# A change to a kernel

A Trainium2 kernel in Tile. Each change is traced through the code before it is run; then its result is given, and at the end why.

## The inputs

From the reference program:

~~~python
D_MODEL = 1024
BATCH = 1
SEQ = 1024
DEPTH = 1
N_META = 16
CHUNK = 128
PAD = CHUNK - N_META
HEAD_DIM = 64
SB_HEADS = 4
SB_W = SB_HEADS * HEAD_DIM
SSD_HEADS = 8
SSD_W = SSD_HEADS * HEAD_DIM
SSD_GROUPS = 2
SSD_STATE = 128
SSD_CONV = 4
SSD_CONV_DIM = SSD_W + 2 * SSD_GROUPS * SSD_STATE
HG_HEADS = 4
HG_DK = 64
HG_DV = 64
HG_W = HG_HEADS * HG_DV
D_MIX = SB_W + SSD_W + HG_W
D_FF = 4 * D_MODEL
EPS = 1e-6
TINY = 1e-30
IN_SIZES = (SB_W, SB_W, SB_W,
            SSD_W, SSD_W, SSD_GROUPS * SSD_STATE, SSD_GROUPS * SSD_STATE, SSD_HEADS,
            HG_HEADS * HG_DK, HG_HEADS * HG_DK, HG_W, HG_W)
D_IN = 3 * SB_W + 2 * SSD_W + 2 * SSD_GROUPS * SSD_STATE + SSD_HEADS + 2 * HG_HEADS * HG_DK + 2 * HG_W
kernel_name = 'hymba_sb_ssd_hgrn2_block'
_first_inputs = setup_inputs
_narrow_inputs = setup_inputs
~~~

The reference program's inputs, by name, type and shape:

~~~text
x: float32 [1, 1024, 1024]
meta_tokens: float32 [16, 1024]
hg_lb_logits: float32 [1, 256]
norm_mix_w: float32 [1, 1024]
w_in: float32 [1, 1024, 3336]
sb_q_norm: float32 [1, 64]
sb_k_norm: float32 [1, 64]
sb_out_norm: float32 [1, 4, 64]
ssd_conv_w: float32 [1, 4, 1024]
ssd_conv_b: float32 [1, 1024]
ssd_dt_bias: float32 [1, 8]
ssd_A_log: float32 [1, 8]
ssd_D: float32 [1, 8]
ssd_norm_w: float32 [1, 2, 256]
hg_out_norm: float32 [1, 4, 64]
w_out: float32 [1, 1024, 1024]
norm_mlp_w: float32 [1, 1024]
w_up: float32 [1, 1024, 4096]
w_down: float32 [1, 4096, 1024]
~~~

## The kernel

This version passes the check below. Parts that the changes do not touch are left out, as marked.

~~~python
from contextlib import ExitStack
import concourse.bass as bass
import concourse.tile as tile
from concourse import mybir
from concourse.masks import make_identity
from concourse._compat import with_exitstack
F32 = mybir.dt.float32
F32R = mybir.dt.float32r
BF16 = mybir.dt.bfloat16
U8 = mybir.dt.uint8
AF = mybir.ActivationFunctionType
ALU = mybir.AluOpType
P = 128
D = 1024
KC = D // P
SEQ = 1024
NT = SEQ // P
NM = 16
L = SEQ + NM
NF = 32
EPS = 1e-6
TINY = 1e-30
NEG = -1e30
C_QK = 0
C_V = 512
C_Z = 768
C_X = 1280
C_DT = 2304
C_Q = 2312
C_F = 2568
C_I = 2824
NV = 264
PIECES = ((0, NM + 2 * P), (NM + 2 * P, 3 * P), (NM + 5 * P, 3 * P))
LEVELS = (1, 2, 4, 8, 16, 32, 64)
MIXK = (0, 1, 6, 7, 2, 3, 4, 5)
TILES = [(0, NM)] + [(NM + i * P, P) for i in range(NT)]
BUFS = dict(g1=4, g2=2, g3=8, wsA=1, wsB=1, k4=4, st=3, a1=1, a2=1, a3=1, a4=1, a5=1, qb=1, f4=1, wT=2,
            igt=1, kt=1, ob=1, cu=3, ca=2, rr=6, ro=2, sm=4)
PBUFS = dict(mf=2, mq=1, pa=2, pb=1, pc=2)
def inner(ap, shape):
    return ap.rearrange("p (n o) -> p n o", o=1).broadcast_to(shape)
def outer(ap, shape):
    return ap.rearrange("p (o n) -> p o n", o=1).broadcast_to(shape)
@with_exitstack
def tile_hybrid_block(
    ctx: ExitStack,
    tc: tile.TileContext,
    x, meta, norm_mix_w, w_in, sb_q_norm, sb_k_norm, sb_out_norm,
    conv_w, conv_b, dt_bias, a_log, ssd_d, ssd_norm_w, hg_out_norm,
    w_out, norm_mlp_w, w_up, w_down, out,
):
    nc = tc.nc
    V, A, G, SY = nc.vector, nc.scalar, nc.gpsimd, nc.sync
    mm, tr = nc.tensor.matmul, nc.tensor.transpose
    pool = ctx.enter_context(tc.tile_pool(name="sb", bufs=1))
    psp = ctx.enter_context(tc.tile_pool(name="psp", bufs=1, space=bass.MemoryType.PSUM))
    drp = ctx.enter_context(tc.tile_pool(name="drp", bufs=1, space=bass.MemoryType.DRAM))
    cnt = [0]
    def sb(shape, tag, dt=F32):
        cnt[0] += 1
        return pool.tile([P] + list(shape), dt, tag=tag, bufs=BUFS[tag], name=f"{tag}_{cnt[0]}")
    def const(shape, name, dt=F32):
        return pool.tile([P] + list(shape), dt, tag=name, bufs=1, name=name)
    def ps(tag):
        cnt[0] += 1
        return psp.tile([P, 512], F32, tag=tag, bufs=PBUFS[tag], name=f"{tag}_{cnt[0]}")
    def dram(shape, name):
        return drp.tile(list(shape), F32, name=name)
# ... lines 69 to 75 left out
    dr_ig = dram([SEQ, 512], "dr_ig")
    dr_o = dram([SEQ, 256], "dr_o")
    dr_g = dram([8, L], "dr_g")
    def split_scaled(src, hi, lo, sc):
        A.activation(hi, src, AF.Identity, scale=sc)
        V.scalar_tensor_tensor(lo, src, sc, hi, ALU.mult, ALU.subtract)
    def rms_r(ss, m, n):
        G.tensor_scalar(ss[:m, :n], ss[:m, :n], 1.0, EPS, ALU.mult, ALU.add)
        G.tensor_tensor(ss[:m, :n], ss[:m, :n], mhalf[:m, :n], op=ALU.pow)
    def rms_tile(tag="rr"):
        return sb([8], tag)
    def queue_after(later, earlier):
        tc.add_manual_dep(later.ins, earlier.ins.name,
                          mybir.DependencyInfo(mybir.DependencyClass.NoSync, mybir.DependencyReason.DATA),
                          reason="issue order")
    def gemm(dst, lhs, rhs, ks=range(KC), after=()):
        ops = [(k, a, b) for k in ks for a, b in ((0, 0), (0, 1), (1, 0))]
        for j, (k, a, b) in enumerate(ops):
            i = mm(dst, lhsT=lhs(k, a), rhs=rhs(k, b), start=(j == 0), stop=(j == len(ops) - 1))
            if after:
                queue_after(i, after[j * len(after) // len(ops)])
    xts, wvs = {}, []
    def load_x(i):
        xt = sb([L + 1], "g3")[:, 0:D]
        SY.dma_start(xt[:TILES[i][1]], meta if i == 0 else xf[(i - 1) * P:i * P, :])
        xts[i] = xt
    def stage_wv(k):
        st = sb([512], "st")
        SY.dma_start(st[:, 0:256], w_in[k * P:(k + 1) * P, C_V:C_V + 256])
        SY.dma_start(st[:, 256:NV], w_in[k * P:(k + 1) * P, C_DT:C_DT + 8])
        wvs.append(st[:, 0:NV])
    rows = sb([512], "a3")
    load_x(1)
# ... lines 109 to 116 left out
    load_x(2)
    ident = const([P], "ident")
    make_identity(nc, ident)
    mhalf = const([8], "mhalf")
    V.memset(mhalf, -0.5)
    nwt = const([3, KC], "nwt")
    pt = ps("pa")
    tr(pt[:, 0:24], rows[0:24, 0:P], ident[0:24, 0:24])
    V.tensor_copy(nwt, pt[:, 0:24].rearrange("p (a k) -> p a k", k=KC))
    identr = const([P], "identr", F32R)
    ident4 = const([512], "ident4", BF16)
    hmask = const([7, 64], "hmask", U8)
    blk1 = const([2], "blk1")
    rowsel = const([P], "rowsel")
    smask = const([P], "smask", F32R)
    wqk = const([64], "wqk")
    dbc = const([3, 8], "dbc")
    cwb = const([8, 5], "cwb")
    def more_constants():
        crow = sb([L], "k4")
        SY.dma_start(crow[0:4, 0:D], conv_w[0])
        SY.dma_start(crow[4:5, 0:D], conv_b)
        wk_ = sb([256], "ob")
        SY.dma_start(wqk, sb_q_norm.broadcast_to([P, 64]))
        SY.dma_start(wk_[:, 0:64], sb_k_norm.broadcast_to([P, 64]))
        for j, src in enumerate((dt_bias, a_log, ssd_d)):
            SY.dma_start(dbc[:, j, :], src.broadcast_to([P, 8]))
        pt = ps("pa")
# ... lines 145 to 153 left out
        G.affine_select(rowsel, rowsel, pattern=[[0, P]], base=-127, channel_multiplier=1,
                        compare_op=ALU.not_equal, fill=1.0)
# ... lines 156 to 160 left out
        hm = sb([7, 64], "a2")
# ... lines 162 to 171 left out
    hT = [[sb([4, L], "g1", F32R) for _ in range(2)] for _ in range(2)]
    def hx(k, a, c0, n):
        return hT[k // 4][a][:, k % 4, c0:c0 + n]
    def in_norm(i):
        col, m = TILES[i]
        xt = xts[i]
        xn = sb([L], "k4")[:, 0:D]
# ... lines 179 to 182 left out
        for q in range(2):
# ... lines 184 to 190 left out
            V.tensor_tensor(lo, src, hi, op=ALU.subtract)
    def gemm_tok(dst, i, w, n0, n1):
        col, m = TILES[i]
        gemm(dst, lambda k, a: hx(k, a, col, m), lambda k, a: w[a][:, k, n0:n1])
# ... lines 195 to 197 left out
    vm = sb([256], "kt")
# ... lines 199 to 216 left out
                vt[j] = sb([L + 1], "g3")[:, 0:D].rearrange("p (a b) -> p a b", b=256)
# ... lines 218 to 222 left out
    def b9(ap):
        return outer(ap, [P, 9, 8])
# ... lines 225 to 230 left out
        A.activation(e, e, AF.Exp, scale=-1.0)
# ... lines 232 to 238 left out
        V.tensor_tensor(er, er, u1, op=ALU.mult)
        V.tensor_tensor(lg, lg, er, op=ALU.subtract)
# ... lines 241 to 246 left out
        gz = sb([L + 1], "g3")
        gs = sb([L + 1], "g3")
# ... lines 249 to 251 left out
            pt = ps("pb")
# ... lines 253 to 265 left out
        cw = sb([L], "k4")
# ... lines 267 to 273 left out
        pt = ps("pb")
        for i, (col, m) in enumerate(TILES):
# ... lines 276 to 279 left out
        pt = ps("pb")
# ... lines 281 to 283 left out
    def load_cols(c0):
        w = [sb([KC, 512], "g2", F32R) for _ in range(2)]
        for k in range(KC):
            st = sb([512], "st")
            SY.dma_start(st, w_in[k * P:(k + 1) * P, c0:c0 + 512])
            split_scaled(st, w[0][:, k, :], w[1][:, k, :], nwt[:, 0, k:k + 1])
        return w
    def load_blk(c0):
        w = sb([KC * NV], "wsA" if nblk[0] % 2 == 0 else "wsB", F32R)
        w = w[:, 0:2 * KC * P].rearrange("p (a k n) -> p a k n", a=2, n=P)
        nblk[0] += 1
        for q in range(2):
            st = sb([512], "st").rearrange("p (k n) -> p k n", n=P)
            SY.dma_start(st, w_in[q * 512:(q + 1) * 512, c0:c0 + P].rearrange("(k p) n -> p k n", p=P))
            for j in range(4):
                k = 4 * q + j
                split_scaled(st[:, j, :], w[:, 0, k, :], w[:, 1, k, :], nwt[:, 0, k:k + 1])
        return w
    def gemm_feat(w, c0, n):
        dst = ps("mf")[:, :n]
        gemm(dst, lambda k, a: w[:, a, k, :], lambda k, a: hx(k, a, c0, n))
        return dst
# ... lines 306 to 316 left out
        a = sb([3 * P], "ca")[:, 0:n]
# ... lines 318 to 323 left out
    dtok = const([8, 2, 2], "dtok")
    def fq_piece(p, wf, wq_, j):
        c0, n = PIECES[j]
        pf = gemm_feat(wf, c0, n)
        fg = sb([3 * P], "ca")[:, 0:n]
        kg = sb([3 * P + 4], "cu")[:, 0:n]
        A.activation(fg, pf, AF.Sigmoid)
        A.activation(kg, pf, AF.Sigmoid, scale=-1.0)
# ... lines 332 to 337 left out
        V.tensor_tensor(q, pq, q, op=ALU.mult)
# ... lines 339 to 344 left out
        pd = ps("pb")
        for i in range(ni):
            mm(pd[:, 2 * i:2 * i + 2], lhsT=kg[:, o0 + i * P:o0 + (i + 1) * P], rhs=blk1, start=True, stop=True)
        V.tensor_copy(dtok[:, i0:i0 + ni, p, :], pd[:, 0:2 * ni].rearrange("p (a b) -> p a b", b=2))
    def head_norm(src, m, nh, tag="a1"):
        nf = sb([8 if tag == "a1" else 4, 64], tag)
        sv = src[:m, :nh * 64].rearrange("p (h d) -> p h d", d=64)
        r = rms_tile("rr" if tag == "a1" else "ro")
        A.activation(nf[:m, :nh], sv, AF.Square, scale=64 ** -0.5)
        V.reduce_sum(r[:m, :nh], nf[:m, :nh], axis=mybir.AxisListType.X)
        rms_r(r, m, nh)
        V.tensor_tensor(nf[:m, :nh], sv, inner(r[:m, :nh], [m, nh, 64]), op=ALU.mult)
        return nf
    def stack(src, m, tag):
        hl = sb([4, 2, 64], tag, F32R)
        A.copy(hl[:m, :, 0, :], src)
        V.tensor_tensor(hl[:m, :, 1, :], src, hl[:m, :, 0, :], op=ALU.subtract)
        pt = ps("pc")
        hf = hl.bitcast(F32)
        for h in range(4):
            tr(pt[:, h * P:h * P + m], hf[:m, h].rearrange("p a d -> p (a d)"), ident[:m, :m])
        return pt
    wq = load_cols(C_QK)
    kT = [sb([L + 1], "g3", F32R) for _ in range(4)]
    qs = {}
    def prep(i):
        col, m = TILES[i]
# ... lines 372 to 380 left out
        pt = stack(nk, m, "a3")
# ... lines 382 to 385 left out
        pt = stack(nf[:, 0:4], m, "a2")
        qh = sb([512], "a4" if i % 2 else "qb", F32R)
        ql = sb([512], "a5" if i % 2 else "f4", F32R)
# ... lines 389 to 394 left out
    def head(i, h, po):
        qh, ql = qs[i]
        C = TILES[i][0] + P
# ... lines 398 to 400 left out
        nhead[0] += 1
        kp = sb([L + 1 if tag == "g3" else L], tag)
        sg = sb([L + 1 if tag == "g3" else L], tag)
        for j in range(npc):
            c0, c1 = cuts[j], cuts[j + 1]
            pz = ps("pa")
            last = j == npc - 1
            mm(pz[:, :c1 - c0], lhsT=qh[:, h * P:(h + 1) * P], rhs=kT[h][:, c0:c1], start=True, stop=False)
            mm(pz[:, :c1 - c0], lhsT=ql[:, h * P:(h + 1) * P], rhs=kT[h][:, c0:c1], start=False, stop=not last)
            if last:
                mm(pz[:, c1 - c0 - P:c1 - c0], lhsT=identr, rhs=smask, start=False, stop=True)
            A.activation(kp[:, c0:c1], pz[:, :c1 - c0], AF.Sigmoid, scale=-1.0)
            A.activation(sg[:, c0:c1], pz[:, :c1 - c0], AF.Sigmoid)
        kr = kp[:, 0:C][:, ::-1]
        V.tensor_tensor_scan(kr, kr, kr, 1.0, ALU.mult, ALU.bypass)
        V.tensor_mul(sg[:, 0:C - 1], sg[:, 0:C - 1], kp[:, 1:C])
        blocks = [(0, NM, vm[0:NM])] + [(NM + j * P, P, vt[j // 4][:, j % 4, :]) for j in range(i)]
        for g0 in range(0, len(blocks), 4):
            grp = blocks[g0:g0 + 4]
            pw = ps("pb")
            for j, (s0, sn, _) in enumerate(grp):
                tr(pw[:sn, j * P:(j + 1) * P], sg[:, s0:s0 + sn], ident)
            wT = sb([512], "wT")
            j0 = 0
            if g0 == 0:
                A.copy(wT[:NM, 0:P], pw[:NM, 0:P])
                j0 = 1
            if len(grp) > j0:
                A.copy(wT[:, j0 * P:len(grp) * P], pw[:, j0 * P:len(grp) * P])
            for j, (s0, sn, vv) in enumerate(grp):
                mm(po[:, h * 64:(h + 1) * 64], lhsT=wT[:sn, j * P:(j + 1) * P], rhs=vv[:, h * 64:(h + 1) * 64],
                   start=(g0 + j == 0), stop=(g0 + j == len(blocks) - 1))
    def z_tile(i, w):
        pz = ps("mf")
        gemm_tok(pz, i, w, 0, 512)
        zs = sb([512], "igt")
        A.activation(zs, pz, AF.Sigmoid)
        V.tensor_tensor(zs, pz, zs, op=ALU.mult)
        SY.dma_start(dr_z[(i - 1) * P:i * P, :], zs)
    im = [None]
    def ig_tile(i, w):
        pz = ps("mf")
        if i == 0:
            gemm_tok(pz[:NM, :256], i, w, 0, 256)
            im[0] = sb([256], "ob")
            A.copy(im[0][:NM], pz[:NM, :256])
            return
        gemm_tok(pz, i, w, 0, 512)
        zs = sb([512], "igt")
        A.copy(zs[:, 0:256], pz[:, 0:256])
        A.activation(zs[:, 256:512], pz[:, 256:512], AF.Sigmoid)
        V.tensor_tensor(zs[:, 256:512], pz[:, 256:512], zs[:, 256:512], op=ALU.mult)
        SY.dma_start(dr_ig[(i - 1) * P:i * P, :], zs)
    fillers = []
    cblk = {}
    def conv_step(f, j):
        if j == 0:
            cblk[f] = load_blk(C_X + f * P)
        conv_piece(f, cblk[f], j)
    def fq_step(p, j):
        if j == 0:
            cblk["f"] = load_blk(C_F + p * P)
            cblk["q"] = load_blk(C_Q + p * P)
        fq_piece(p, cblk["f"], cblk["q"], j)
    for f in range(8):
        for j in range(3):
            fillers.append((conv_step, f, j))
    for p in range(2):
        for j in range(3):
            fillers.append((fq_step, p, j))
    def fill(n=1):
        for _ in range(n):
            if fillers:
                s = fillers.pop(0)
                s[0](*s[1:])
    prep(0)
    prep(1)
    for i in range(1, 9):
        if i < 8:
            prep(i + 1)
        else:
            wz = load_cols(C_Z)
        po = ps("pc")
        for h in range(4):
            head(i, h, po)
            if i > 1:
                fill()
        on = head_norm(po, P, 4, "ob")
        SY.dma_start(dr_o[(i - 1) * P:i * P, :], on.rearrange("p h d -> p (h d)"))
        fill(0)
    fill(len(fillers))
    decays()
    for i in range(1, 9):
        z_tile(i, wz)
    wi = load_cols(C_I)
    wo = [[None, None], [None, None]]
    def load_wo():
        for q in range(2):
            wo[q] = [sb([4 * L], "g1", F32R)[:, 0:4096].rearrange("p (k n) -> p k n", n=512) for _ in range(2)]
            for k in range(KC):
                st = sb([512], "st")
                SY.dma_start(st, w_out[MIXK[k] * P:(MIXK[k] + 1) * P, q * 512:(q + 1) * 512])
                split_scaled(st, wo[q][0][:, k, :], wo[q][1][:, k, :], nwt[:, 2, k:k + 1])
    sst = const([512], "sst")
    hst = const([2, 64], "hst")
    def ssd_tokens(xb, m):
        pt = ps("pb")
        for j in range(4):
            tr(pt[:m, j * P:(j + 1) * P], xb[:, j, :m], ident)
        xt = sb([8, 64], "a1")
        A.copy(xt[:m].rearrange("p h d -> p (h d)"), pt[:m])
        pb = ps("mq")
        for j in range(2):
            tr(pb[:m, j * P:(j + 1) * P], xb[:, 4 + j, :m], ident)
        bt = sb([3 * P + 4], "cu")
        A.copy(bt[:m, 0:256], pb[:m, 0:256])
        return xt, bt
    def ssd_scaled(xt, c, m):
        xd = sb([8, 64], "a2")
        G.tensor_tensor(xd[:m], xt[:m], inner(dtt[:m, c, :], [m, 8, 64]), op=ALU.mult)
        xw = sb([8, 64], "a3")
        G.tensor_tensor(xw[:m], xd[:m], inner(cwt[:m, c, 1, :], [m, 8, 64]), op=ALU.mult)
        return xd, xw
    def ssd_state(bt, xw, m):
        pst = ps("mq")
        for g in range(2):
            mm(pst[:, g * 256:(g + 1) * 256], lhsT=bt[:m, g * P:(g + 1) * P],
               rhs=xw[:m, 4 * g:4 * g + 4, :], start=True, stop=True)
        return pst
    def hg_levels(qb, kx, f4, S, levels, m):
        for b in levels:
            li = LEVELS.index(b)
            n = m // (2 * b)
            kv = kx[:, :, 0:m].rearrange("p q (n t b) -> p q n t b", t=2, b=b)
            fv = f4[:, :, 0:m].rearrange("p q (n t b) -> p q n t b", t=2, b=b)
            f2 = f4[:, 0::2, 0:m].rearrange("p q (n t b) -> p q n t b", t=2, b=b)
            if qb is not None:
                qv = qb.rearrange("p q (n t b) -> p q n t b", t=2, b=b)
                sv = S.rearrange("p q (n t b) -> p q n t b", t=2, b=b)
                pl = ps("pa")
                for p in range(2):
                    lvl = mm(pl[:, p * P:(p + 1) * P], lhsT=kx[:, p, :], rhs=qv[:, 2 * p:2 * p + 2, :, 1, :],
                       start=True, stop=True)
                marks.append(lvl)
                V.tensor_tensor(qv[:, :, :, 1, :], qv[:, :, :, 1, :],
                                fv[:, :, :, 0, 0:1].broadcast_to([P, 4, n, b]), op=ALU.mult)
                msk = hmask[:, li:li + 1, :].broadcast_to([P, 4, 64]).rearrange("p q (n b) -> p q n b", b=b)
                V.copy_predicated(sv[:, :, :, 1, :], msk,
                                  pl[:, 0:256].rearrange("p (q n b) -> p q n b", q=4, b=b))
            G.tensor_tensor(kv[:, :, :, 0, :], kv[:, :, :, 0, :],
                            f2[:, :, :, 1, 0:1].broadcast_to([P, 2, n, b]), op=ALU.mult)
            if 2 * b < m or qb is not None:
                G.tensor_tensor(fv[:, :, :, 0, 0], fv[:, :, :, 0, 0], fv[:, :, :, 1, 0], op=ALU.mult)
    def hg_tokens(kx, m):
        pt = ps("pc")
        for p in range(2):
            tr(pt[:m, p * P:(p + 1) * P], kx[:, p, :m], ident)
        kt = sb([256], "kt")
        A.copy(kt[:m], pt[:m, 0:256])
        return kt
    def hg_kv(kt, iv, m):
        pk = ps("pc")
        for p in range(2):
            mm(pk[:, p * P:(p + 1) * P], lhsT=kt[:m, p * P:(p + 1) * P], rhs=iv[:m, p * P:(p + 1) * P],
               start=True, stop=True)
        return pk.rearrange("p (q h d) -> p q h d", q=4, d=64)
    def halves(fn):
        for h in range(2):
            fn(slice(64 * h, 64 * h + 64), h)
    def meta_states():
        xb = sb([L], "k4")[:, 0:8 * NM].rearrange("p (f t) -> p f t", t=NM)
        SY.dma_start(xb, dr_x[:, :, 0:NM].rearrange("f p t -> p f t"))
        xt, bt = ssd_tokens(xb, NM)
        _, xw = ssd_scaled(xt, 0, NM)
        pst = ssd_state(bt, xw, NM)
        A.copy(sst, pst)
        kx = sb([3 * P + 4], "cu")[:, 0:256].rearrange("p (q t) -> p q t", t=P)
        SY.dma_start(kx[:, :, 0:NM], dr_k[:, :, 0:NM].rearrange("f p t -> p f t"))
        f4 = sb([4, P], "f4")
        for h in range(2):
            SY.dma_start(f4[:, h::2, 0:NM], dr_f[:, :, 0:NM].rearrange("f p t -> p f t"))
        hg_levels(None, kx, f4, None, (1, 2, 4, 8), NM)
        kt = hg_tokens(kx, NM)
        pk = hg_kv(kt, im[0], NM)
        halves(lambda s, h: V.tensor_copy(hst[s], pk[s, 0:2, h, :]))
    h2, mixes, marks, hgt = [], {}, [], {}
    def mixers(c):
        t0 = (c - 1) * P
        cs = slice(NM + t0, NM + t0 + P)
        mix = sb([KC * NV], "wsA" if c % 2 else "wsB", F32R)
        mix = mix[:, 0:2 * KC * P].rearrange("p (a k n) -> p a k n", a=2, n=P)
        mixes[c] = mix
        if c <= 2:
            if c == 1:
                qf = sb([4, P], "qb"), sb([4, P], "f4"), sb([4, P], "a5")
            else:
                qf = sb([L + 1], "g3")[:, 0:D].rearrange("p (a q t) -> p a q t", a=2, t=P)
                qf = qf[:, 0], qf[:, 1], sb([4, P], "wT")
            halves(lambda s, h: G.memset(qf[0][s, 1 - h::2, :], 0.0))
            G.memset(qf[2], 0.0)
            hgt[c % 2] = qf
        qb, f4, S = hgt[c % 2]
        halves(lambda s, h: SY.dma_start(qb[s, h::2, :], dr_qf[:, s, cs].rearrange("f p t -> p f t")))
        kx = sb([3 * P + 4], "cu")[:, 0:256].rearrange("p (q t) -> p q t", t=P)
        SY.dma_start(kx, dr_k[:, :, cs].rearrange("f p t -> p f t"))
        for h in range(2):
            SY.dma_start(f4[:, h::2, :], dr_f[:, :, cs].rearrange("f p t -> p f t"))
        xb = sb([L], "k4")[:, 0:D].rearrange("p (f t) -> p f t", t=P)
        SY.dma_start(xb, dr_x[:, :, cs].rearrange("f p t -> p f t"))
        dec = sb([L], "k4")[:, 0:D].rearrange("p (h t) -> p h t", t=P)
        SY.dma_start(dec, dr_g[:, cs].rearrange("(o h) t -> o h t", o=1).broadcast_to([P, 8, P]))
        ig = sb([512], "igt")
        SY.dma_start(ig, dr_ig[t0:t0 + P, :])
        zt = sb([512], "a4")
        SY.dma_start(zt, dr_z[t0:t0 + P, :])
        del marks[:]
        hg_levels(qb, kx, f4, S, LEVELS, P)
        xt, bt = ssd_tokens(xb, P)
        xd, xw = ssd_scaled(xt, c, P)
        pc = ps("pb")
        for g in range(2):
            mm(pc[:, g * P:(g + 1) * P], lhsT=xb[:, 4 + g, :], rhs=xb[:, 6 + g, :], start=True, stop=True)
        for g in range(2):
            dg = dec[:, 4 * g:4 * g + 4, :].rearrange("p h t -> p (h t)")
            V.tensor_tensor_scan(dg, dg, ident4, 0.0, ALU.mult, ALU.add)
            V.tensor_tensor(dec[:, 4 * g:4 * g + 4, :], outer(pc[:, g * P:(g + 1) * P], [P, 4, P]),
                            dec[:, 4 * g:4 * g + 4, :], op=ALU.mult)
        y = sb([8, 64], "wT")
        yf = y.rearrange("p h d -> p (h d)")
        py = ps("mq")
        for g in range(2):
            mm(py[:, g * 256:(g + 1) * 256], lhsT=xb[:, 6 + g, :], rhs=sst[:, g * 256:(g + 1) * 256],
               start=True, stop=True)
        V.tensor_tensor(y, py.rearrange("p (h d) -> p h d", d=64), inner(cwt[:, c, 0, :], [P, 8, 64]), op=ALU.mult)
        pst = ssd_state(bt, xw, P)
        s3 = sst.rearrange("p (h d) -> p h d", d=64)
        V.tensor_tensor(s3, s3, inner(tot[:, c - 1, :], [P, 8, 64]), op=ALU.mult)
        V.tensor_tensor(sst, pst, sst, op=ALU.add)
        py = ps("pb")
        for h in range(8):
            mm(py[:, h * 64:(h + 1) * 64], lhsT=dec[:, h, :], rhs=xd[:, h, :], start=True, stop=True)
        G.tensor_tensor(xt, xt, inner(dbc[:, 2, :], [P, 8, 64]), op=ALU.mult)
        V.tensor_tensor(yf, py, yf, op=ALU.add)
        V.tensor_tensor(yf, yf, xt.rearrange("p h d -> p (h d)"), op=ALU.add)
        G.tensor_tensor(yf, yf, zt, op=ALU.mult)
        r = rms_tile()
        for g in range(2):
            A.activation(xd[:, 4 * g:4 * g + 4, :], y[:, 4 * g:4 * g + 4, :], AF.Square, scale=256 ** -0.5,
                         accum_out=r[:, g:g + 1])
        rms_r(r, P, 2)
        for g in range(2):
            A.activation(y[:, 4 * g:4 * g + 4, :], y[:, 4 * g:4 * g + 4, :], AF.Identity, scale=r[:, g:g + 1])
        pt = ps("pb")
        for j in range(4):
            tr(pt[:, j * P:(j + 1) * P], yf[:, j * P:(j + 1) * P], ident)
        p4 = pt.rearrange("p (k t) -> p k t", t=P)
        A.copy(mix[:, 0, 4:8, :], p4)
        V.tensor_tensor(mix[:, 1, 4:8, :], p4, mix[:, 0, 4:8, :], op=ALU.subtract)
        kt = hg_tokens(kx, P)
        po = ps("pc")
        for q in range(4):
            o = po[:, q * 64:(q + 1) * 64]
            mm(o, lhsT=S[:, q, :], rhs=ig[:, q * 64:(q + 1) * 64], start=True, stop=False)
            mm(o, lhsT=qb[:, q, :], rhs=hst[:, q // 2, :], start=False, stop=True)
        pk = hg_kv(kt, ig, P)
        V.tensor_tensor(hst, hst, f4[:, 0::2, 0:1].broadcast_to([P, 2, 64]), op=ALU.mult)
        halves(lambda s, h: V.tensor_tensor(hst[s], pk[s, 0:2, h, :], hst[s], op=ALU.add))
        ot = sb([3 * P], "ca")[:, 0:256].rearrange("p (h d) -> p h d", d=64)
        otf = ot.rearrange("p h d -> p (h d)")
        G.tensor_tensor(ot, ig[:, 0:256].rearrange("p (h d) -> p h d", d=64),
                        inner(dtok[:, c - 1].rearrange("p a b -> p (a b)"), [P, 4, 64]), op=ALU.mult)
        V.tensor_tensor(otf, po[:, 0:256], otf, op=ALU.add)
        r = rms_tile()
        sq = ig[:, 0:256]
        A.activation(sq, otf, AF.Square, scale=64 ** -0.5)
        V.reduce_sum(r[:, 0:4], sq.rearrange("p (h d) -> p h d", d=64), axis=mybir.AxisListType.X)
        rms_r(r, P, 4)
        V.tensor_tensor(ot, ot, inner(r[:, 0:4], [P, 4, 64]), op=ALU.mult)
        G.tensor_tensor(otf, otf, ig[:, 256:512], op=ALU.mult)
        ob = sb([256], "ob")
        SY.dma_start(ob, dr_o[t0:t0 + P, :])
        pt = ps("pc")
        for j in range(2):
            tr(pt[:, j * P:(j + 1) * P], ob[:, j * P:(j + 1) * P], ident)
        for j in range(2):
            tr(pt[:, (2 + j) * P:(3 + j) * P], otf[:, j * P:(j + 1) * P], ident)
        p4 = pt.rearrange("p (k t) -> p k t", t=P)
        A.copy(mix[:, 0, 0:4, :], p4)
        V.tensor_tensor(mix[:, 1, 0:4, :], p4, mix[:, 0, 0:4, :], op=ALU.subtract)
    def out_proj(c):
        t0 = (c - 1) * P
        mix = mixes[c]
        hh = sb([L + 1], "g3")[:, 0:D]
        SY.dma_start(hh, xf[t0:t0 + P, :])
        for q in range(2):
            pp = ps("mf")
            gemm(pp, lambda k, a: mix[:, a, k, :], lambda k, a: wo[q][a][:, k, :],
                 ks=(4, 5, 6, 7, 0, 1, 2, 3), after=(marks[2:5], marks[5:7])[q])
            V.tensor_tensor(hh[:, q * 512:(q + 1) * 512], pp, hh[:, q * 512:(q + 1) * 512], op=ALU.add)
        h2.append(hh)
    hn = [None, None]
    def mlp_norm(c):
        half, off = (c - 1) // 4, ((c - 1) % 4) * P
        if off == 0:
            if half == 0:
                hn[0] = [sb([KC, 512], "g2", F32R) for _ in range(2)]
            else:
                hn[1] = [sb([4 * L], "g1", F32R)[:, 0:4096].rearrange("p (k n) -> p k n", n=512) for _ in range(2)]
        hh = h2[c - 1]
        xn = sb([L], "k4")[:, 0:D]
        r = rms_tile()
        A.activation(xn, hh, AF.Square, scale=D ** -0.5, accum_out=r[:, 0:1])
        rms_r(r, P, 1)
        V.tensor_scalar(xn, hh, r[:, 0:1], None, ALU.mult)
        for q in range(2):
            pt = ps("mf")
            for j in range(4):
                tr(pt[:, j * P:(j + 1) * P], xn[:, (4 * q + j) * P:(4 * q + j + 1) * P], ident)
            src = pt.rearrange("p (k t) -> p k t", t=P)
            hi, lo = (hn[half][a][:, 4 * q:4 * q + 4, off:off + P] for a in range(2))
            A.copy(hi, src)
            V.tensor_tensor(lo, src, hi, op=ALU.subtract)
    for i in range(0, 4):
        ig_tile(i, wi)
    meta_states()
    mixers(1)
    for i in range(4, 9):
        ig_tile(i, wi)
    load_wo()
    for c in range(2, 9):
        mixers(c)
        if 3 <= c <= 6:
            mlp_norm(c - 2)
        out_proj(c - 1)
    del marks[:]
    out_proj(8)
    def load_up(c):
        w = sb([4 * L], "g1", F32R)[:, 0:4096].rearrange("p (a k n) -> p a k n", a=2, n=256)
        for q in range(4):
            st = sb([512], "st").rearrange("p (k n) -> p k n", n=256)
            SY.dma_start(st, w_up[q * 256:(q + 1) * 256, c * 256:(c + 1) * 256].rearrange("(k p) n -> p k n", p=P))
            for j in range(2):
                k = 2 * q + j
                split_scaled(st[:, j, :], w[:, 0, k, :], w[:, 1, k, :], nwt[:, 1, k:k + 1])
        return w
    def load_down(c):
        w = sb([4 * L], "g1", F32R)[:, 0:4096].rearrange("p (f a n) -> p f a n", f=2, n=D)
        for j in range(2):
            for q in range(2):
                st = sb([512], "st")
                qs_ = slice(q * 512, (q + 1) * 512)
                SY.dma_start(st, w_down[(2 * c + j) * P:(2 * c + j + 1) * P, qs_])
                G.tensor_scalar(w[:, j, 0, qs_], st, 1.0, 0.0, ALU.mult, ALU.add)
                V.tensor_tensor(w[:, j, 1, qs_], st, w[:, j, 0, qs_], op=ALU.subtract)
        return w
    wu, wd = load_up(0), load_down(0)
    for c in range(5, 9):
        mlp_norm(c)
    for c in range(NF // 2):
        if c:
            wu, wd = load_up(c), load_down(c)
        us = []
        for j in range(2):
            if c % 2 == 0:
                u = sb([KC * NV], "wsA" if j == 0 else "wsB", F32R)[:, 0:2048]
                u = u.rearrange("p (h a n) -> p h a n", h=2, a=2)
                uh = [u[:, 0], u[:, 1]]
            else:
                uh = [sb([L], "k4", F32R)[:, 0:1024].rearrange("p (a n) -> p a n", a=2) for _ in range(2)]
            us.append(uh)
            for half in range(2):
                pu = ps("mf")
                gemm(pu, lambda k, a: wu[:, a, k, j * P:(j + 1) * P], lambda k, a: hn[half][a][:, k, :])
                ru = sb([512], "a1" if half == 0 else "a3")
                A.activation(ru, pu, AF.Relu)
                sq = sb([512], "a2" if half == 0 else "a4")
                V.tensor_mul(sq, ru, ru)
                A.copy(uh[half][:, 0, :], sq)
                V.tensor_tensor(uh[half][:, 1, :], sq, uh[half][:, 0, :], op=ALU.subtract)
        for t in range(NT):
            half, off = t // 4, (t % 4) * P
            for q in range(2):
                qs_ = slice(q * 512, (q + 1) * 512)
                pd = ps("pa" if q == 0 else "pc")
                gemm(pd, lambda k, a: us[k][half][:, a, off:off + P], lambda k, a: wd[:, k, a, qs_], ks=range(2))
                V.tensor_tensor(h2[t][:, qs_], pd, h2[t][:, qs_], op=ALU.add)
            if c == NF // 2 - 1:
                SY.dma_start(outf[t * P:(t + 1) * P, :], h2[t])
_INS = ["x", "meta_tokens", "norm_mix_w", "w_in", "sb_q_norm", "sb_k_norm", "sb_out_norm",
        "ssd_conv_w", "ssd_conv_b", "ssd_dt_bias", "ssd_A_log", "ssd_D", "ssd_norm_w", "hg_out_norm",
        "w_out", "norm_mlp_w", "w_up", "w_down"]
def kernel(**inputs):
    import numpy as _np
    import concourse.bacc as _bacc
    from concourse.bass_utils import run_bass_kernel_spmd as _run
    nc = _bacc.Bacc("TRN2", target_bir_lowering=False, num_devices=1)
    arrays, args = {}, []
    for name in _INS:
        a = _np.ascontiguousarray(inputs[name])
        arrays[f"in_{name}_dram"] = a
        args.append(nc.dram_tensor(f"in_{name}_dram", a.shape, mybir.dt.from_np(a.dtype), kind="ExternalInput").ap())
    args.append(nc.dram_tensor("out_0_dram", (1, SEQ, D), F32, kind="ExternalOutput").ap())
    with tile.TileContext(nc, schedule_with_timeline_sim=True) as tc:
        tile_hybrid_block(tc, *args)
    r = _run(nc, [arrays], core_ids=[0])
    return r.results[0]["out_0_dram"]
~~~

## The check

Each version is built for the chip and then run in the instruction-level simulator with its race detector on. The run must end, and the outputs must be finite and agree with the reference within bounds. A version can fail by a data race, a semaphore race, a deadlock, NaN or inf, wrong values, a read of memory that it has not written, or a refusal by the build. The simulator fills memory that was never written with NaN and refuses most reads of bytes that still belong to an earlier tile. Tile gives a tile its slot at its first write; tiles of one tag take their slots in the order in which the code first writes them, while other ready work may be reordered; a deadlock over slots is found when the kernel is built.

## Change 1, to the kernel above

~~~diff
--- before.py
+++ after.py
@@ -51,7 +51,18 @@
 ):
     nc = tc.nc
     V, A, G, SY = nc.vector, nc.scalar, nc.gpsimd, nc.sync
-    mm, tr = nc.tensor.matmul, nc.tensor.transpose
+    fixed, last = [False], [None]
+    def queue(i):
+        if fixed[0] and last[0] is not None:
+            tc.add_manual_dep(i.ins, last[0].ins.name,
+                              mybir.DependencyInfo(mybir.DependencyClass.NoSync, mybir.DependencyReason.DATA),
+                              reason="issue order")
+        last[0] = i
+        return i
+    def mm(*a, **k):
+        return queue(nc.tensor.matmul(*a, **k))
+    def tr(*a, **k):
+        return queue(nc.tensor.transpose(*a, **k))
     pool = ctx.enter_context(tc.tile_pool(name="sb", bufs=1))
     psp = ctx.enter_context(tc.tile_pool(name="psp", bufs=1, space=bass.MemoryType.PSUM))
     drp = ctx.enter_context(tc.tile_pool(name="drp", bufs=1, space=bass.MemoryType.DRAM))
@@ -84,16 +95,14 @@
         G.tensor_tensor(ss[:m, :n], ss[:m, :n], mhalf[:m, :n], op=ALU.pow)
     def rms_tile(tag="rr"):
         return sb([8], tag)
-    def queue_after(later, earlier):
-        tc.add_manual_dep(later.ins, earlier.ins.name,
-                          mybir.DependencyInfo(mybir.DependencyClass.NoSync, mybir.DependencyReason.DATA),
-                          reason="issue order")
-    def gemm(dst, lhs, rhs, ks=range(KC), after=()):
+    def gemm_steps(dst, lhs, rhs, ks=range(KC)):
         ops = [(k, a, b) for k in ks for a, b in ((0, 0), (0, 1), (1, 0))]
         for j, (k, a, b) in enumerate(ops):
-            i = mm(dst, lhsT=lhs(k, a), rhs=rhs(k, b), start=(j == 0), stop=(j == len(ops) - 1))
-            if after:
-                queue_after(i, after[j * len(after) // len(ops)])
+            mm(dst, lhsT=lhs(k, a), rhs=rhs(k, b), start=(j == 0), stop=(j == len(ops) - 1))
+            yield
+    def gemm(*args, **kw):
+        for _ in gemm_steps(*args, **kw):
+            pass
     xts, wvs = {}, []
     def load_x(i):
         xt = sb([L + 1], "g3")[:, 0:D]
@@ -438,19 +447,24 @@
         V.tensor_tensor(zs, pz, zs, op=ALU.mult)
         SY.dma_start(dr_z[(i - 1) * P:i * P, :], zs)
     im = [None]
-    def ig_tile(i, w):
+    def ig_steps(i, w):
         pz = ps("mf")
         if i == 0:
             gemm_tok(pz[:NM, :256], i, w, 0, 256)
             im[0] = sb([256], "ob")
             A.copy(im[0][:NM], pz[:NM, :256])
             return
-        gemm_tok(pz, i, w, 0, 512)
+        col = TILES[i][0]
+        yield from gemm_steps(pz, lambda k, a: hx(k, a, col, P), lambda k, a: w[a][:, k, :])
         zs = sb([512], "igt")
         A.copy(zs[:, 0:256], pz[:, 0:256])
         A.activation(zs[:, 256:512], pz[:, 256:512], AF.Sigmoid)
         V.tensor_tensor(zs[:, 256:512], pz[:, 256:512], zs[:, 256:512], op=ALU.mult)
         SY.dma_start(dr_ig[(i - 1) * P:i * P, :], zs)
+    def take(steps, n):
+        for _ in range(n):
+            if next(steps, True):
+                break
     fillers = []
     cblk = {}
     def conv_step(f, j):
@@ -539,9 +553,8 @@
                 sv = S.rearrange("p q (n t b) -> p q n t b", t=2, b=b)
                 pl = ps("pa")
                 for p in range(2):
-                    lvl = mm(pl[:, p * P:(p + 1) * P], lhsT=kx[:, p, :], rhs=qv[:, 2 * p:2 * p + 2, :, 1, :],
+                    mm(pl[:, p * P:(p + 1) * P], lhsT=kx[:, p, :], rhs=qv[:, 2 * p:2 * p + 2, :, 1, :],
                        start=True, stop=True)
-                marks.append(lvl)
                 V.tensor_tensor(qv[:, :, :, 1, :], qv[:, :, :, 1, :],
                                 fv[:, :, :, 0, 0:1].broadcast_to([P, 4, n, b]), op=ALU.mult)
                 msk = hmask[:, li:li + 1, :].broadcast_to([P, 4, 64]).rearrange("p q (n b) -> p q n b", b=b)
@@ -583,8 +596,34 @@
         kt = hg_tokens(kx, NM)
         pk = hg_kv(kt, im[0], NM)
         halves(lambda s, h: V.tensor_copy(hst[s], pk[s, 0:2, h, :]))
-    h2, mixes, marks, hgt = [], {}, [], {}
-    def mixers(c):
+    h2, mixes, hgt = [], {}, {}
+    hn, ups = [None, None], []
+    def mlp_pre(c, tags):
+        hh = h2[c - 1]
+        w = D // len(tags)
+        xn = [sb([L if t == "k4" else w], t)[:, 0:w] for t in tags]
+        r, r2 = rms_tile(), rms_tile()
+        for j, t in enumerate(xn):
+            A.activation(t, hh[:, j * w:(j + 1) * w], AF.Square, scale=D ** -0.5, accum_out=r[:, j:j + 1])
+        if len(xn) > 1:
+            G.tensor_tensor(r[:, 0:1], r[:, 0:1], r[:, 1:2], op=ALU.add)
+        rms_r(r, P, 1)
+        for j, t in enumerate(xn):
+            A.activation(t, hh[:, j * w:(j + 1) * w], AF.Identity, scale=r[:, 0:1])
+        return xn
+    def mlp_tr(c, xn):
+        half, off = (c - 1) // 4, ((c - 1) % 4) * P
+        w = D // len(xn)
+        for q in range(2):
+            pt = ps("mf")
+            for j in range(4):
+                col = (4 * q + j) * P
+                tr(pt[:, j * P:(j + 1) * P], xn[col // w][:, col % w:col % w + P], ident)
+            src = pt.rearrange("p (k t) -> p k t", t=P)
+            hi, lo = (hn[half][a][:, 4 * q:4 * q + 4, off:off + P] for a in range(2))
+            A.copy(hi, src)
+            V.tensor_tensor(lo, src, hi, op=ALU.subtract)
+    def chunk(c, steps, per):
         t0 = (c - 1) * P
         cs = slice(NM + t0, NM + t0 + P)
         mix = sb([KC * NV], "wsA" if c % 2 else "wsB", F32R)
@@ -592,13 +631,12 @@
         mixes[c] = mix
         if c <= 2:
             if c == 1:
-                qf = sb([4, P], "qb"), sb([4, P], "f4"), sb([4, P], "a5")
+                hgt[1] = sb([4, P], "qb"), sb([4, P], "f4"), sb([4, P], "a5")
             else:
                 qf = sb([L + 1], "g3")[:, 0:D].rearrange("p (a q t) -> p a q t", a=2, t=P)
-                qf = qf[:, 0], qf[:, 1], sb([4, P], "wT")
-            halves(lambda s, h: G.memset(qf[0][s, 1 - h::2, :], 0.0))
-            G.memset(qf[2], 0.0)
-            hgt[c % 2] = qf
+                hgt[0] = qf[:, 0], qf[:, 1], sb([4, P], "wT")
+            halves(lambda s, h: G.memset(hgt[c % 2][0][s, 1 - h::2, :], 0.0))
+            G.memset(hgt[c % 2][2], 0.0)
         qb, f4, S = hgt[c % 2]
         halves(lambda s, h: SY.dma_start(qb[s, h::2, :], dr_qf[:, s, cs].rearrange("f p t -> p f t")))
         kx = sb([3 * P + 4], "cu")[:, 0:256].rearrange("p (q t) -> p q t", t=P)
@@ -613,18 +651,29 @@
         SY.dma_start(ig, dr_ig[t0:t0 + P, :])
         zt = sb([512], "a4")
         SY.dma_start(zt, dr_z[t0:t0 + P, :])
-        del marks[:]
-        hg_levels(qb, kx, f4, S, LEVELS, P)
-        xt, bt = ssd_tokens(xb, P)
-        xd, xw = ssd_scaled(xt, c, P)
-        pc = ps("pb")
-        for g in range(2):
-            mm(pc[:, g * P:(g + 1) * P], lhsT=xb[:, 4 + g, :], rhs=xb[:, 6 + g, :], start=True, stop=True)
-        for g in range(2):
-            dg = dec[:, 4 * g:4 * g + 4, :].rearrange("p h t -> p (h t)")
-            V.tensor_tensor_scan(dg, dg, ident4, 0.0, ALU.mult, ALU.add)
-            V.tensor_tensor(dec[:, 4 * g:4 * g + 4, :], outer(pc[:, g * P:(g + 1) * P], [P, 4, P]),
-                            dec[:, 4 * g:4 * g + 4, :], op=ALU.mult)
+        ob = sb([256], "ob")
+        SY.dma_start(ob, dr_o[t0:t0 + P, :])
+        nc_ = c - 2 if 3 <= c <= 6 else None
+        for n, b in enumerate(LEVELS):
+            hg_levels(qb, kx, f4, S, (b,), P)
+            if n == 0:
+                xt, bt = ssd_tokens(xb, P)
+            elif n == 1:
+                xd, xw = ssd_scaled(xt, c, P)
+                pc = ps("pb")
+                for g in range(2):
+                    mm(pc[:, g * P:(g + 1) * P], lhsT=xb[:, 4 + g, :], rhs=xb[:, 6 + g, :], start=True, stop=True)
+            elif n in (2, 3):
+                g = n - 2
+                dg = dec[:, 4 * g:4 * g + 4, :].rearrange("p h t -> p (h t)")
+                V.tensor_tensor_scan(dg, dg, ident4, 0.0, ALU.mult, ALU.add)
+                V.tensor_tensor(dec[:, 4 * g:4 * g + 4, :], outer(pc[:, g * P:(g + 1) * P], [P, 4, P]),
+                                dec[:, 4 * g:4 * g + 4, :], op=ALU.mult)
+            elif n == 4:
+                if nc_:
+                    xn = mlp_pre(nc_, ("k4",))
+                G.tensor_tensor(xt, xt, inner(dbc[:, 2, :], [P, 8, 64]), op=ALU.mult)
+            take(steps, per)
         y = sb([8, 64], "wT")
         yf = y.rearrange("p h d -> p (h d)")
         py = ps("mq")
@@ -632,108 +681,89 @@
             mm(py[:, g * 256:(g + 1) * 256], lhsT=xb[:, 6 + g, :], rhs=sst[:, g * 256:(g + 1) * 256],
                start=True, stop=True)
         V.tensor_tensor(y, py.rearrange("p (h d) -> p h d", d=64), inner(cwt[:, c, 0, :], [P, 8, 64]), op=ALU.mult)
+        py = ps("pb")
+        for h in range(8):
+            mm(py[:, h * 64:(h + 1) * 64], lhsT=dec[:, h, :], rhs=xd[:, h, :], start=True, stop=True)
+        take(steps, 1000 if c < 8 else 6)
+        V.tensor_tensor(yf, py, yf, op=ALU.add)
+        V.tensor_tensor(yf, yf, xt.rearrange("p h d -> p (h d)"), op=ALU.add)
+        G.tensor_tensor(yf, yf, zt, op=ALU.mult)
+        rs = rms_tile()
+        for g in range(2):
+            A.activation(xd[:, 4 * g:4 * g + 4, :], y[:, 4 * g:4 * g + 4, :], AF.Square, scale=256 ** -0.5,
+                         accum_out=rs[:, g:g + 1])
+        kt = hg_tokens(kx, P)
+        po = ps("pc")
+        for q in range(4):
+            o = po[:, q * 64:(q + 1) * 64]
+            mm(o, lhsT=S[:, q, :], rhs=ig[:, q * 64:(q + 1) * 64], start=True, stop=False)
+            mm(o, lhsT=qb[:, q, :], rhs=hst[:, q // 2, :], start=False, stop=True)
+        ot = sb([3 * P], "ca")[:, 0:256].rearrange("p (h d) -> p h d", d=64)
+        otf = ot.rearrange("p h d -> p (h d)")
+        G.tensor_tensor(ot, ig[:, 0:256].rearrange("p (h d) -> p h d", d=64),
+                        inner(dtok[:, c - 1].rearrange("p a b -> p (a b)"), [P, 4, 64]), op=ALU.mult)
+        V.tensor_tensor(otf, po[:, 0:256], otf, op=ALU.add)
+        ro = rms_tile("ro")
+        sq = sb([3 * P], "ca")[:, 0:256]
+        A.activation(sq, otf, AF.Square, scale=64 ** -0.5)
+        V.reduce_sum(ro[:, 0:4], sq.rearrange("p (h d) -> p h d", d=64), axis=mybir.AxisListType.X)
+        pk = hg_kv(kt, ig, P)
+        rms_r(rs, P, 2)
+        for g in range(2):
+            A.activation(y[:, 4 * g:4 * g + 4, :], y[:, 4 * g:4 * g + 4, :], AF.Identity, scale=rs[:, g:g + 1])
+        rms_r(ro, P, 4)
+        V.tensor_tensor(ot, ot, inner(ro[:, 0:4], [P, 4, 64]), op=ALU.mult)
+        G.tensor_tensor(otf, otf, ig[:, 256:512], op=ALU.mult)
         pst = ssd_state(bt, xw, P)
         s3 = sst.rearrange("p (h d) -> p h d", d=64)
         V.tensor_tensor(s3, s3, inner(tot[:, c - 1, :], [P, 8, 64]), op=ALU.mult)
         V.tensor_tensor(sst, pst, sst, op=ALU.add)
-        py = ps("pb")
-        for h in range(8):
-            mm(py[:, h * 64:(h + 1) * 64], lhsT=dec[:, h, :], rhs=xd[:, h, :], start=True, stop=True)
-        G.tensor_tensor(xt, xt, inner(dbc[:, 2, :], [P, 8, 64]), op=ALU.mult)
-        V.tensor_tensor(yf, py, yf, op=ALU.add)
-        V.tensor_tensor(yf, yf, xt.rearrange("p h d -> p (h d)"), op=ALU.add)
-        G.tensor_tensor(yf, yf, zt, op=ALU.mult)
-        r = rms_tile()
-        for g in range(2):
-            A.activation(xd[:, 4 * g:4 * g + 4, :], y[:, 4 * g:4 * g + 4, :], AF.Square, scale=256 ** -0.5,
-                         accum_out=r[:, g:g + 1])
-        rms_r(r, P, 2)
-        for g in range(2):
-            A.activation(y[:, 4 * g:4 * g + 4, :], y[:, 4 * g:4 * g + 4, :], AF.Identity, scale=r[:, g:g + 1])
+        V.tensor_tensor(hst, hst, f4[:, 0::2, 0:1].broadcast_to([P, 2, 64]), op=ALU.mult)
+        halves(lambda s, h: V.tensor_tensor(hst[s], pk[s, 0:2, h, :], hst[s], op=ALU.add))
+        if nc_:
+            if nc_ == 1:
+                hn[0] = [sb([KC, 512], "g2", F32R) for _ in range(2)]
+            mlp_tr(nc_, xn)
+        take(steps, 1000)
+        p2 = ps("pc")
+        for j in range(2):
+            tr(p2[:, j * P:(j + 1) * P], ob[:, j * P:(j + 1) * P], ident)
         pt = ps("pb")
         for j in range(4):
             tr(pt[:, j * P:(j + 1) * P], yf[:, j * P:(j + 1) * P], ident)
         p4 = pt.rearrange("p (k t) -> p k t", t=P)
         A.copy(mix[:, 0, 4:8, :], p4)
         V.tensor_tensor(mix[:, 1, 4:8, :], p4, mix[:, 0, 4:8, :], op=ALU.subtract)
-        kt = hg_tokens(kx, P)
-        po = ps("pc")
-        for q in range(4):
-            o = po[:, q * 64:(q + 1) * 64]
-            mm(o, lhsT=S[:, q, :], rhs=ig[:, q * 64:(q + 1) * 64], start=True, stop=False)
-            mm(o, lhsT=qb[:, q, :], rhs=hst[:, q // 2, :], start=False, stop=True)
-        pk = hg_kv(kt, ig, P)
-        V.tensor_tensor(hst, hst, f4[:, 0::2, 0:1].broadcast_to([P, 2, 64]), op=ALU.mult)
-        halves(lambda s, h: V.tensor_tensor(hst[s], pk[s, 0:2, h, :], hst[s], op=ALU.add))
-        ot = sb([3 * P], "ca")[:, 0:256].rearrange("p (h d) -> p h d", d=64)
-        otf = ot.rearrange("p h d -> p (h d)")
-        G.tensor_tensor(ot, ig[:, 0:256].rearrange("p (h d) -> p h d", d=64),
-                        inner(dtok[:, c - 1].rearrange("p a b -> p (a b)"), [P, 4, 64]), op=ALU.mult)
-        V.tensor_tensor(otf, po[:, 0:256], otf, op=ALU.add)
-        r = rms_tile()
-        sq = ig[:, 0:256]
-        A.activation(sq, otf, AF.Square, scale=64 ** -0.5)
-        V.reduce_sum(r[:, 0:4], sq.rearrange("p (h d) -> p h d", d=64), axis=mybir.AxisListType.X)
-        rms_r(r, P, 4)
-        V.tensor_tensor(ot, ot, inner(r[:, 0:4], [P, 4, 64]), op=ALU.mult)
-        G.tensor_tensor(otf, otf, ig[:, 256:512], op=ALU.mult)
-        ob = sb([256], "ob")
-        SY.dma_start(ob, dr_o[t0:t0 + P, :])
-        pt = ps("pc")
         for j in range(2):
-            tr(pt[:, j * P:(j + 1) * P], ob[:, j * P:(j + 1) * P], ident)
-        for j in range(2):
-            tr(pt[:, (2 + j) * P:(3 + j) * P], otf[:, j * P:(j + 1) * P], ident)
-        p4 = pt.rearrange("p (k t) -> p k t", t=P)
+            tr(p2[:, (2 + j) * P:(3 + j) * P], otf[:, j * P:(j + 1) * P], ident)
+        p4 = p2.rearrange("p (k t) -> p k t", t=P)
         A.copy(mix[:, 0, 0:4, :], p4)
         V.tensor_tensor(mix[:, 1, 0:4, :], p4, mix[:, 0, 0:4, :], op=ALU.subtract)
-    def out_proj(c):
+    def out_steps(c):
         t0 = (c - 1) * P
         mix = mixes[c]
         hh = sb([L + 1], "g3")[:, 0:D]
         SY.dma_start(hh, xf[t0:t0 + P, :])
+        h2.append(hh)
         for q in range(2):
             pp = ps("mf")
-            gemm(pp, lambda k, a: mix[:, a, k, :], lambda k, a: wo[q][a][:, k, :],
-                 ks=(4, 5, 6, 7, 0, 1, 2, 3), after=(marks[2:5], marks[5:7])[q])
+            yield from gemm_steps(pp, lambda k, a: mix[:, a, k, :], lambda k, a: wo[q][a][:, k, :],
+                                  ks=(4, 5, 6, 7, 0, 1, 2, 3))
             V.tensor_tensor(hh[:, q * 512:(q + 1) * 512], pp, hh[:, q * 512:(q + 1) * 512], op=ALU.add)
-        h2.append(hh)
-    hn = [None, None]
-    def mlp_norm(c):
-        half, off = (c - 1) // 4, ((c - 1) % 4) * P
-        if off == 0:
-            if half == 0:
-                hn[0] = [sb([KC, 512], "g2", F32R) for _ in range(2)]
-            else:
-                hn[1] = [sb([4 * L], "g1", F32R)[:, 0:4096].rearrange("p (k n) -> p k n", n=512) for _ in range(2)]
-        hh = h2[c - 1]
-        xn = sb([L], "k4")[:, 0:D]
-        r = rms_tile()
-        A.activation(xn, hh, AF.Square, scale=D ** -0.5, accum_out=r[:, 0:1])
-        rms_r(r, P, 1)
-        V.tensor_scalar(xn, hh, r[:, 0:1], None, ALU.mult)
-        for q in range(2):
-            pt = ps("mf")
-            for j in range(4):
-                tr(pt[:, j * P:(j + 1) * P], xn[:, (4 * q + j) * P:(4 * q + j + 1) * P], ident)
-            src = pt.rearrange("p (k t) -> p k t", t=P)
-            hi, lo = (hn[half][a][:, 4 * q:4 * q + 4, off:off + P] for a in range(2))
-            A.copy(hi, src)
-            V.tensor_tensor(lo, src, hi, op=ALU.subtract)
-    for i in range(0, 4):
-        ig_tile(i, wi)
+    def ig_all(tiles):
+        for i in tiles:
+            yield from ig_steps(i, wi)
+    for _ in ig_all(range(0, 4)):
+        pass
     meta_states()
-    mixers(1)
-    for i in range(4, 9):
-        ig_tile(i, wi)
+    fixed[0] = True
+    chunk(1, ig_all(range(4, 9)), 17)
     load_wo()
     for c in range(2, 9):
-        mixers(c)
-        if 3 <= c <= 6:
-            mlp_norm(c - 2)
-        out_proj(c - 1)
-    del marks[:]
-    out_proj(8)
+        chunk(c, out_steps(c - 1), 6 if c < 8 else 5)
+    for _ in out_steps(8):
+        pass
+    fixed[0] = False
     def load_up(c):
         w = sb([4 * L], "g1", F32R)[:, 0:4096].rearrange("p (a k n) -> p a k n", a=2, n=256)
         for q in range(4):
@@ -753,9 +783,10 @@
                 G.tensor_scalar(w[:, j, 0, qs_], st, 1.0, 0.0, ALU.mult, ALU.add)
                 V.tensor_tensor(w[:, j, 1, qs_], st, w[:, j, 0, qs_], op=ALU.subtract)
         return w
+    hn[1] = [sb([4 * L], "g1", F32R)[:, 0:4096].rearrange("p (k n) -> p k n", n=512) for _ in range(2)]
     wu, wd = load_up(0), load_down(0)
     for c in range(5, 9):
-        mlp_norm(c)
+        mlp_tr(c, mlp_pre(c, ("k4",)))
     for c in range(NF // 2):
         if c:
             wu, wd = load_up(c), load_down(c)
@@ -771,9 +802,9 @@
             for half in range(2):
                 pu = ps("mf")
                 gemm(pu, lambda k, a: wu[:, a, k, j * P:(j + 1) * P], lambda k, a: hn[half][a][:, k, :])
+                sq = sb([512], "a2" if half == 0 else "a4")
                 ru = sb([512], "a1" if half == 0 else "a3")
                 A.activation(ru, pu, AF.Relu)
-                sq = sb([512], "a2" if half == 0 else "a4")
                 V.tensor_mul(sq, ru, ru)
                 A.copy(uh[half][:, 0, :], sq)
                 V.tensor_tensor(uh[half][:, 1, :], sq, uh[half][:, 0, :], op=ALU.subtract)
~~~

### Trace

**Step 1. The hunks in order.**
- `mm`/`tr` become wrappers. `queue` adds a NoSync edge from each TensorE instruction to the previous one while `fixed[0]` is true.
- `gemm` becomes the generator `gemm_steps` plus a driver. The `after=` edges go.
- `ig_tile` becomes `ig_steps` (tags `mf`, `igt`, and `ob` for i = 0). `take` is new.
- `hg_levels` no longer records `marks`.
- `mlp_norm` splits into `mlp_pre` (`k4`, `rr`) and `mlp_tr` (`mf`).
- `mixers` becomes `chunk(c, steps, per)`. `ob` loads early, `sq` moves from `ig` to a second `ca` tile, `ro` replaces one `rr`, and the foreign gemm steps are woven in.
- `out_proj` becomes `out_steps` with an earlier `h2.append`.
- The driver sets `fixed[0] = True` and calls `chunk(1, ig_all(range(4, 9)), 17)`.
- `hn[1]` is created before `load_up(0)`, and the `sq`/`ru` creation order is swapped.
- `BUFS` and `PBUFS` have no hunk: `igt=1`, `mf=2`, `k4=4`, `cu=3`, `ca=2`, `ob=1`, `g3=8`.

**Step 2. The wrappers.** `last[0]` is updated even while `fixed[0]` is false, so the first wrapped instruction of `chunk(1, ...)` is tied to the last TensorE instruction of `meta_states`. From there each `mm` or `tr` follows its predecessor in trace order. The local `last` in `head` is that function's own name and does not disturb the closure. Every edge points backwards in the trace, so the edges alone form no cycle. They do remove any freedom to lift a later matmul over one that lacks a slot.

**Step 3. `take` and exhaustion.** A yield gives `None`, which is false. An exhausted generator gives `True` and stops the loop. For tiles 4 to 8, `gemm_steps` yields 8 × 3 = 24 times each, 120 in all. Seven levels at 17 steps reach 119 yields, and `take(steps, 1000)` finishes the rest. For `out_steps` the count is 2 × 24 = 48. At c < 8 the levels take 42 and the following take drains it. At c = 8 they take 35, then 6, and the later 1000 drains the rest. No steps are lost.

**Step 4. `igt` in chunk 1.** Does the one slot serve both users? In `chunk`, before the levels:
`ig = sb([512], "igt")`, `SY.dma_start(ig, dr_ig[t0:t0 + P, :])`.
Its source row block was produced by tile 1 in `ig_all(range(0, 4))`, so this DMA can run once the `zs` of tile 3 is released. It then holds the only `igt` slot. Its readers, in trace order after all seven level takes and after `take(steps, 1000 if c < 8 else 6)`, are:
`mm(o, lhsT=S[:, q, :], rhs=ig[:, q * 64:(q + 1) * 64], ...)`, the `G.tensor_tensor(ot, ig[:, 0:256]...)`, `pk = hg_kv(kt, ig, P)` and `G.tensor_tensor(otf, otf, ig[:, 256:512], ...)`.

Inside the takes, `ig_steps` runs `zs = sb([512], "igt")`, whose first write is `A.copy(zs[:, 0:256], pz[:, 0:256])`. Tiles of one tag are first written in code order, so `zs` of tile 4 comes after `ig` and must await its release.

**Step 5. Where the tiles fall among the levels.**
- Level b = 1 takes yields 1 to 17, all from tile 4, whose `pz` takes one `mf` slot.
- Level b = 2 takes 18 to 34. Resuming after yield 24 traces the sigmoid, copy, multiply and DMA of tile 4, then `pz` of tile 5 takes the second `mf` slot.
- Level b = 4 takes 35 to 51. Resuming after yield 48 traces the tail of tile 5, and yield 49 is the first matmul of tile 6. It needs a third `mf` tile against `mf=2`.
- The last level ends at 119, in tile 8. The `po` matmuls are traced only after that.

**Step 6. Can an `mf` slot come free for tile 6?** Tile 4's `pz` is read by `A.copy(zs...)`, `A.activation(zs...)` and `V.tensor_tensor(zs...)`. All of them write `zs`, so none can run before the `igt` slot is given. Tile 5's `pz` is in the same position, behind tile 4's `zs`. Earlier `mf` users (tiles 0 to 3) have drained their own tiles and do not add a third slot. The chain is then:
- tile 6's first matmul needs tile 4's or tile 5's `pz` released;
- that needs a `zs` of tag `igt`;
- that needs `ig` released;
- that needs the `po` matmuls and `hg_kv`, which read `ig`;
- those are behind tile 6's first matmul by the edges of `queue`, since `fixed[0] = True` stands before `chunk(1, ...)`.

The chain closes on itself. No other engine supplies a way out: the TensorE reads of `ig` are mandatory users and their place in the order is fixed.

**Step 7. Does the older code order bear on this?** There, `mixers(1)` was traced in full before `ig_tile(4)`, so every reader of `ig` preceded the first `zs` of tile 4. The `ig` readers then waited on none of those gemms. The interleaving with one `igt` slot is what differs.

**Step 8. The other single-slot tag, `ob`.** `im[0]` is last read by `hg_kv(kt, im[0], NM)` in `meta_states`, which precedes chunk 1. The early `ob` load can then take the slot. In later chunks it waits for the previous chunk's `tr(p2...)`, which is earlier in the TensorE order. This one closes.

**Step 9. `cu`, `ca`, `k4`, `g3`.**
- `cu`: `kx`, `bt`, and the next `kx` fill three slots. The next `bt` waits for the older `kx`, released by `hg_tokens` of the earlier chunk.
- `ca`: `ot` and `sq` are two tiles for two slots, both finished within a chunk.
- `k4`: `xb`, `dec`, `xn` and the next `xb` make four. The next `dec` waits for an earlier chunk's reads.
- `g3`: the `qf` tile plus seven `hh` tiles make eight. The eighth `hh` is made by `out_steps(8)` after chunk 8 last reads `hgt[0]`.

None of these forms a second cycle.

**Step 10. Data order of the moved reads.** `mlp_pre(nc_)` in chunk c reads `h2[c - 3]`, filled by `out_steps(c - 2)`, which chunk c − 1 drained. `rms_r` reads only column 0 of `r`, which `accum_out` wrote. `r2` is never accessed. `hn[0]` (tag `g2`) follows the last use of `wi`, which chunk 1 drains. In code order `g1` is first written by `wu`, `wd` and then the `hn[1]` pair, four tiles for four slots.

The accumulation groups of interleaved gemms sit in their own `mf` banks. The Trainium skill's PSUM page says that `first_mm` clears only the bank and quadrants of its own output, so the woven groups do not clear one another's bits.

**Step 11. Weighing.** The moved reads and remaining tags closed. The slot cycle of steps 4 to 6 stands on every schedule: one `igt` slot held by `ig`, two `mf` slots held by tiles 4 and 5, and a fixed TensorE order that puts the release behind tile 6. Slot deadlocks are found while the kernel is being built, before any value is computed. The forecast is a deadlock in chunk 1.

Verdict before the run: it deadlocks (chance of passing: 3 in 100).

### Result

The version deadlocked.

~~~text
DeadlockException: Deadlock detected!
Tile g3_999_6318 (needed by I-6319, InstDMACopy from kernel.py::746) is waiting for a slot of tag 'g3' of pool 'sb' (bufs=8); all of that tag's slots are held by g3_710_4702, g3_723_4742, g3_761_4960, g3_806_5201, g3_849_5440, g3_892_5679, g3_935_5918, g3_973_6136.
Tile a4_716_4719 (needed by I-4720, InstDMACopy from kernel.py::653) is waiting for a slot of tag 'a4' of pool 'sb' (bufs=1); all of that tag's slots are held by a4_649_4332.
Tile k4_751_4931 (needed by I-4932, InstDMACopy from kernel.py::647) is waiting for a slot of tag 'k4' of pool 'sb' (bufs=4); all of that tag's slots are held by k4_646_4326, k4_647_4328, k4_713_4713, k4_714_4715.
Tile g1_689_4633 (needed by I-4637, InstActivation from kernel.py::91) is waiting for a slot of tag 'g1' of pool 'sb' (bufs=4); all of that tag's slots are held by g1_10_113, g1_11_114, g1_12_115, g1_9_112.
Tile st_694_4647 (needed by I-4648, InstDMACopy from kernel.py::516) is waiting for a slot of tag 'st' of pool 'sb' (bufs=3); all of that tag's slots are held by st_691_4635, st_692_4639, st_693_4643.
Tile ob_717_4721 (needed by I-4722, InstDMACopy from kernel.py::655) is waiting for a slot of tag 'ob' of pool 'sb' (bufs=1); all of that tag's slots are held by ob_650_4334.
Tile igt_661_4394 (needed by I-4395, InstTensorCopy from kernel.py::460) is waiting for a slot of tag 'igt' of pool 'sb' (bufs=1); all of that tag's slots are held by igt_648_4330.
Tile mf_665_4438 (needed by I-4439, InstMatmult from kernel.py::63) is waiting for a slot of tag 'mf' of pool 'psp' (bufs=2); all of that tag's slots are held by mf_656_4355, mf_662_4399.
If the tiles on a line above must be live at the same time, raise bufs= for their tag or give some of them another tag.
  line 834, in kernel: with tile.TileContext(nc, schedule_with_timeline_sim=True) as tc:
~~~

## Trying a fix

Steps 4 to 6 found this cycle. `igt_648_4330` is chunk 1's `ig`; `igt_661_4394` is tile 4's `zs`, blocked at `A.copy`. `mf_656_4355` and `mf_662_4399` are the `pz` of tiles 4 and 5; `mf_665_4438` is tile 6's. The gemm outputs need a slot that `ig` does not hold.

~~~diff
--- before.py
+++ after.py
@@ -457,5 +457,5 @@
         col = TILES[i][0]
         yield from gemm_steps(pz, lambda k, a: hx(k, a, col, P), lambda k, a: w[a][:, k, :])
-        zs = sb([512], "igt")
+        zs = sb([512], "wT")
         A.copy(zs[:, 0:256], pz[:, 0:256])
         A.activation(zs[:, 256:512], pz[:, 256:512], AF.Sigmoid)
~~~

The two `wT` slots are free once the heads end. Tiles 4 to 7 pass through before `y`; tile 8 needs only the slot beside `y`, and its DMA frees it for chunk 2's `S`. Thus `pz` drains while `ig` stays live, and the SBUF total is unchanged. The other tags close by recount: `k4`, `cu`, `ca`, `pb`, `mq` and `pc` wait only on earlier work. A fault hidden in later chunks, or a race, is the remaining risk, judged small. Chance of passing: 86 in 100.

The patched version passed the check.

The run confirms that the build finds no deadlock and that the simulator's checks pass; the patched version was not run on a chip. The patch cures the fault and keeps the interleaving and the fixed TensorE order. In exchange, the `zs` tiles share two `wT` slots with `y` and chunk 2's `S`. `igt=2` in `BUFS` would take 2048 more bytes per partition, and by the tag sums (212,256 bytes already, against about 212,800) they do not fit; no run tested it.

## Why change 1 failed

The rules are Tile's slot order, stated with the check, and the NoSync edges that the code's own `queue` adds. A slot passes on only after its tile's last reader, and those edges keep TensorE from running its own reads of `ig` ahead of the matmul that waits. Before the change, all of `mixers(1)` preceded `ig_tile(4)`, so no reader of `ig` stood behind these gemms.

On a chip. The build stops while the instructions are being ordered, so no program exists and nothing reaches a chip.

The trace in hindsight. The forecast was right, and steps 4 to 6 decided it. Recounted: 5 × 24 = 120 yields, 7 × 17 = 119, 2 × 24 = 48, 7 × 6 = 42 and 7 × 5 = 35 all hold.

Step 8 has a false wording: it calls `ob` the other single-slot tag, but `BUFS` also gives one slot to `kt`, `a1` to `a5`, `qb`, `f4`, `wsA` and `wsB`, and `PBUFS` gives one to `mq` and `pb`. The trace did not check these. The forecast does not rest on it.

The patched version still has the `ob`, `cu`, `ca`, `k4`, `g3` and `g1` uses that steps 8 to 10 closed, and it passes the check. That settles them for the build and the simulator. The trace named no second fault, and the run showed none.

To carry over. When a change interleaves one generator's gemms into another block and also pins TensorE's issue order, check every tag the two share. Where a shared tag has no free slot left, count how many woven gemms are traced before the last use of a tile that holds one of its slots, and compare that with the PSUM slots they need.
